# A change to a kernel

A Trainium2 kernel in Tile. Each change is traced through the code before it is run; then its result is given, and at the end why.

## The inputs

From the reference program:

~~~python
D_MODEL = 4096
BATCH = 1
SEQ = 256
DEPTH = 1
GRID_W = 64
CTX_LEN = 256
EXPAND = 2
MIX_W = EXPAND * D_MODEL
LRU_W = MIX_W // 2
POOL_W = MIX_W - LRU_W
LRU_HEADS = 16
LRU_HEAD_DIM = LRU_W // LRU_HEADS
CONV_W = 4
CONV_LEFT = 1
LRU_C = 8.0
POOL_WINDOWS = (2, 4, 8, 16)
POOL_GROUPS = len(POOL_WINDOWS)
POOL_GROUP_DIM = POOL_W // POOL_GROUPS
EPS = 1e-6
kernel_name = 'hybrid_rglru_pool_dit_block'
_drawn_inputs = setup_inputs
def setup_inputs(seed: int = 0) -> dict:
    key = jax.random.key(seed)
    ks = jax.random.split(key, 20)
    D = D_MODEL
    f32 = jnp.float32
    x = jax.random.normal(ks[0], (BATCH, SEQ, D), f32)
    c = jax.random.normal(ks[1], (BATCH, D), f32)
    ctx = jax.random.normal(ks[2], (BATCH, CTX_LEN, D), f32)
    c_ctx = jax.random.normal(ks[3], (D,), f32)
    w_ada = jax.random.normal(ks[4], (DEPTH, D, 3 * D), f32) * (0.5 * D ** -0.5)
    b_ada = 0.01 * jax.random.normal(ks[5], (DEPTH, 3 * D), f32)
    g_norm = 1.0 + 0.05 * jax.random.normal(ks[6], (DEPTH, D), f32)
    w_in = jax.random.normal(ks[7], (DEPTH, D, 2 * MIX_W), f32) * D ** -0.5
    conv_w = jax.random.normal(ks[8], (DEPTH, CONV_W, LRU_W), f32) * CONV_W ** -0.5
    conv_b = 0.01 * jax.random.normal(ks[9], (DEPTH, LRU_W), f32)
    a_target = jax.random.uniform(ks[10], (DEPTH, 2, LRU_W), f32, minval=0.9, maxval=0.999) ** (1.0 / LRU_C)
    lru_lambda = jnp.log(a_target) - jnp.log1p(-a_target)
    w_rgate = jax.random.normal(ks[11], (DEPTH, 2, LRU_HEADS, LRU_HEAD_DIM, LRU_HEAD_DIM), f32) * LRU_HEAD_DIM ** -0.5
    b_rgate = 0.01 * jax.random.normal(ks[12], (DEPTH, 2, LRU_W), f32)
    w_igate = jax.random.normal(ks[13], (DEPTH, 2, LRU_HEADS, LRU_HEAD_DIM, LRU_HEAD_DIM), f32) * LRU_HEAD_DIM ** -0.5
    b_igate = 0.01 * jax.random.normal(ks[14], (DEPTH, 2, LRU_W), f32)
    w_pool = jax.random.normal(ks[15], (DEPTH, POOL_GROUPS, POOL_GROUP_DIM, POOL_GROUP_DIM), f32) * POOL_GROUP_DIM ** -0.5
    b_pool = 0.01 * jax.random.normal(ks[16], (DEPTH, POOL_W), f32)
    pool_scale = 1.0 + 0.1 * jax.random.normal(ks[17], (DEPTH, POOL_W), f32)
    w_out = jax.random.normal(ks[18], (DEPTH, MIX_W, D), f32) * MIX_W ** -0.5
    g_final = 1.0 + 0.05 * jax.random.normal(ks[19], (D,), f32)
    return {'x': x, 'c': c, 'ctx': ctx, 'c_ctx': c_ctx, 'w_ada': w_ada, 'b_ada': b_ada,
            'g_norm': g_norm, 'w_in': w_in, 'conv_w': conv_w, 'conv_b': conv_b,
            'lru_lambda': lru_lambda, 'w_rgate': w_rgate, 'b_rgate': b_rgate,
            'w_igate': w_igate, 'b_igate': b_igate, 'w_pool': w_pool, 'b_pool': b_pool,
            'pool_scale': pool_scale, 'w_out': w_out, 'g_final': g_final}
def setup_inputs(seed=0):
    import zlib
    import numpy as np
    out = dict(_drawn_inputs(seed))
    spreads = {}
    factors = {'b_ada': 2.9,
     'g_norm': 2.701,
     'conv_b': 4.109,
     'b_rgate': 64.0,
     'b_igate': 64.0,
     'b_pool': 8.0,
     'pool_scale': 4.641}
    for name, (base, spread) in spreads.items():
        noise = np.random.default_rng([zlib.crc32(name.encode()), seed]).standard_normal(out[name].shape)
        drawn = base * np.exp(spread * noise) if base else spread * noise
        out[name] = __import__('jax').numpy.asarray(drawn.astype(out[name].dtype))
    for name, factor in factors.items():
        out[name] = (out[name] * factor).astype(out[name].dtype)
    return out
~~~

## The kernel

This version passes the check below.

~~~python
from contextlib import ExitStack
import concourse.bass as bass
import concourse.tile as tile
from concourse import bass_utils, mybir
from concourse._compat import with_exitstack
F32 = mybir.dt.float32
F32R = mybir.dt.float32r
AF = mybir.ActivationFunctionType
ALU = mybir.AluOpType
ADD, SUB, MUL = ALU.add, ALU.subtract, ALU.mult
P = 128
D = 4096
KT = D // P
T = 256
T2 = 2 * T
HEADS = 16
KEEP = 8
DELAY = 8
GATE3 = (0.04, 0.64)
GATE_FROM, GATE_END = 0.9, 0.99
SPILL_Y = 10
EPS = 1e-6
POOL_ADDS = 3
EARLY = 4
LRU_SPAN = 90
RAWB, HIB, LOB = 6, 4, 3
LOOK = 4
LOOK_A = 2
X_STEP = 4
SHARES = (16, 4, 12, 4, 0, 0, 0, 0, 0, 0, 0, 0)
CHUNKS = (2, 2, 4, 4, 4, 4, 4, 4, 4)
W = 1024
_VEC = {}
_n = 0
for _name, _cnt in (("b_ada", 96), ("g_norm", 32), ("conv_w", 128), ("conv_b", 32),
                    ("lam", 64), ("b_r", 64), ("b_i", 64), ("b_pool", 32),
                    ("pool_scale", 32), ("g_final", 32)):
    _VEC[_name] = (_n, _cnt)
    _n += _cnt
NVEC = _n
def spread(main, side, lo=0.0, hi=1.0):
    out, done, n = [], 0, len(main)
    a, b = lo * n, hi * n
    for i, m in enumerate(main):
        out.append(m)
        want = min(len(side), max(0, int((i + 1 - a) / (b - a) * len(side) + 1e-9)))
        while done < want:
            out.append(side[done])
            done += 1
    return out + side[done:]
@with_exitstack
def block_kernel(ctx, tc, xc, cvec, vecs, consts, w_ss, w_gate, w_xa, w_lat, w_pool, w_rec, w_out, out):
    nc = tc.nc
    act, dve, pe = nc.scalar, nc.vector, nc.tensor
    cpool = ctx.enter_context(tc.tile_pool(name="consts", bufs=1))
    spool = ctx.enter_context(tc.tile_pool(name="slots", bufs=61))
    tpool = ctx.enter_context(tc.tile_pool(name="temps", bufs=14))
    dram = ctx.enter_context(tc.tile_pool(name="spill", bufs=1, space=bass.MemoryType.DRAM))
    rawp = ctx.enter_context(tc.tile_pool(name="raw", bufs=RAWB))
    hip = ctx.enter_context(tc.tile_pool(name="hi", bufs=HIB))
    lop = ctx.enter_context(tc.tile_pool(name="lo", bufs=LOB))
    ps_mm = ctx.enter_context(tc.tile_pool(name="ps_mm", bufs=4, space=bass.MemoryType.PSUM))
    ps_2 = ctx.enter_context(tc.tile_pool(name="ps_2", bufs=2, space=bass.MemoryType.PSUM))
    def slot(name, dt=F32):
        return spool.tile([P, 512], dt, name=name, tag="s")
    def temp(name, dt=F32):
        return tpool.tile([P, 512], dt, name=name, tag="t")
    def mm_tile():
        return ps_mm.tile([P, 512], F32, name="mm", tag="mm")
    def wide_tile():
        return ps_2.tile([P, 1024], F32, name="wide", tag="wide")
    def load_raw(src):
        t = rawp.tile([P, W], F32, name="raw", tag="raw")
        nc.sync.dma_start(out=t, in_=src)
        return t
    def load_w(src, eng=None):
        raw = load_raw(src)
        hi = hip.tile([P, W], F32R, name="hi", tag="hi")
        act.copy(out=hi, in_=raw)
        lo = lop.tile([P, W], F32R, name="lo", tag="lo")
        (eng or dve).tensor_tensor(out=lo, in0=raw, in1=hi.bitcast(F32), op=SUB)
        return hi, lo
    def run(events):
        queues = {}
        for kind, look in (("w", LOOK), ("a", LOOK_A)):
            queues[kind] = [[e for e in events if e[0] == kind], [], 0, look]
        for e in events:
            if e[0] == "s":
                e[1]()
                continue
            for kind in ("w", "a"):
                q = queues[kind]
                q[2] += e[0] == kind
                while len(q[1]) < min(len(q[0]), q[2] + q[3]):
                    n = q[0][len(q[1])]
                    q[1].append(load_w(n[1], n[3]) if kind == "w" else load_raw(n[1]))
            q = queues[e[0]]
            r, q[1][q[2] - 1] = q[1][q[2] - 1], None
            e[2](r)
    def W_(src, f, eng=None):
        return ("w", src, f, eng)
    def A_(src, f):
        return ("a", src, f)
    def S_(f):
        return ("s", f)
    def split(hi, lo, src):
        act.copy(out=hi, in_=src)
        dve.tensor_tensor(out=lo, in0=src, in1=hi.bitcast(F32), op=SUB)
    cst = cpool.tile([P, 276], F32, name="cst")
    nc.sync.dma_start(out=cst, in_=consts)
    ident = cst[:, 0:4]
    sel = cst[:, 4:20].rearrange("p (v m) -> p v m", v=4)
    sel_r = cpool.tile([P, 4, 4], F32R, name="sel_r")
    act.copy(out=sel_r, in_=sel)
    inv_cnt = cst[:, 20:276].rearrange("p (g t) -> p g t", g=4)
    sc = temp("sc")[:, 0:2 * KT].rearrange("p (k v) -> p k v", v=2)
    nc.sync.dma_start(out=sc, in_=cvec)
    vec = cpool.tile([P, NVEC], F32, name="vec")
    ones = cpool.tile([P, P], F32, name="ones")
    nc.gpsimd.memset(ones, 1.0)
    def vcol(name, i):
        o = _VEC[name][0] + i
        return vec[:, o:o + 1]
    def vrange(name, a, b):
        o = _VEC[name][0]
        return vec[:, o + a:o + b]
    sig = temp("sig")[:, 0:2 * KT].rearrange("p (k v) -> p k v", v=2)
    act.activation(out=sig, in_=sc, func=AF.Sigmoid)
    sc6 = cpool.tile([P, KT, 6], F32, name="sc6")
    nc.gpsimd.memset(sc6, 0.0)
    dve.tensor_tensor(out=sc6[:, :, 2:4], in0=sc, in1=sig, op=MUL)
    act.activation(out=sig, in_=sig, func=AF.Sqrt)
    def rstd_of(ps, r, v, s):
        dve.tensor_scalar(out=v, in0=ps, scalar1=1.0 / D, scalar2=EPS, op0=MUL, op1=ADD)
        act.activation(out=s, in_=v, func=AF.Sqrt)
        dve.reciprocal(out=r, in_=s)
        dve.tensor_tensor(out=v, in0=v, in1=r, op=MUL)
        dve.tensor_tensor(out=v, in0=v, in1=r, op=MUL)
        dve.scalar_tensor_tensor(out=r, in0=v, scalar=-3.0, in1=r, op0=ADD, op1=MUL)
    colA = cpool.tile([P, KT, 2], F32, name="colA")
    colB = cpool.tile([P, KT, 2], F32, name="colB")
    gate = cpool.tile([P, KT], F32, name="gate")
    b1, gn, gf = vrange("b_ada", 32, 64), vrange("g_norm", 0, 32), vrange("g_final", 0, 32)
    NC = len(CHUNKS)
    chunk_kt, ss_base, xa_base = [], [0], [0]
    k0 = 0
    for n in CHUNKS:
        chunk_kt.append((k0, n))
        k0 += n
        ss_base.append(ss_base[-1] + n * 8)
        xa_base.append(xa_base[-1] + n * 4)
    def take_rows(rows_ps, nv, width):
        rb = temp("rows")
        act.copy(out=rb[0:nv, :width], in_=rows_ps[0:nv, :width])
        return rb
    def to_cols(rb, nv, width, dst):
        cols = mm_tile()
        nb = width // P
        for b in range(nb):
            pe.matmul(out=cols[:, nv * b:nv * b + nv], lhsT=rb[0:nv, b * P:(b + 1) * P], rhs=ident[0:nv, 0:nv],
                      start=True, stop=True)
        dst(cols[:, 0:nv * nb].rearrange("p (b v) -> p b v", v=nv))
    def finish_mod(c, shift, scale):
        k0, n = chunk_kt[c]
        def b3(ap):
            return ap.unsqueeze(2).broadcast_to([P, n, 2])
        A, B = colA[:, k0:k0 + n, :], colB[:, k0:k0 + n, :]
        dve.tensor_tensor(out=B, in0=shift, in1=b3(vrange("b_ada", k0, k0 + n)), op=ADD)
        dve.tensor_tensor(out=A, in0=scale, in1=b3(b1[:, k0:k0 + n]), op=ADD)
        dve.tensor_tensor(out=A, in0=A, in1=b3(gn[:, k0:k0 + n]), op=MUL)
    def accumulate(raw, j, width, k, accs, nv, part, fins, first, last):
        seg = raw[:, j * width:(j + 1) * width]
        for v in range(nv):
            s = sc6[:, k, 2 + v:3 + v]
            if first:
                dve.tensor_scalar(out=accs[v][:, :width], in0=seg, scalar1=s, scalar2=None, op0=MUL)
            elif not last:
                dve.scalar_tensor_tensor(out=accs[v][:, :width], in0=seg, scalar=s, in1=accs[v][:, :width],
                                         op0=MUL, op1=ADD)
            else:
                for h in range(width // part):
                    fin = temp("fin")
                    cut = slice(h * part, (h + 1) * part)
                    dve.scalar_tensor_tensor(out=fin[:, :part], in0=seg[:, cut], scalar=s, in1=accs[v][:, cut],
                                             op0=MUL, op1=ADD)
                    fins[h, v] = fin
    def ada_units(c):
        k0, n = chunk_kt[c]
        part = n * P
        width = 2 * part
        per = W // width
        nt = KT // per
        shared = [i for i in range(nt) if (i + 1) * SHARES[c] // nt > i * SHARES[c] // nt]
        own = [i for i in range(nt) if i not in shared]
        total = len(shared) * per * 2 + (8 if own else 0)
        st = {"n": 0}
        def product(lhsT, rhs):
            if st["n"] == 0:
                st["rows"] = mm_tile()
            pe.matmul(out=st["rows"][0:4, :part], lhsT=lhsT, rhs=rhs, start=(st["n"] == 0), stop=(st["n"] == total - 1))
            st["n"] += 1
        def unit(i):
            def f(raw):
                for j in range(per):
                    k = i * per + j
                    if i in shared:
                        for h in range(2):
                            o = j * width + h * part
                            product(sc6[:, k, 2 - 2 * h:6 - 2 * h], raw[:, o:o + part])
                        continue
                    first = i == own[0] and j == 0
                    if first:
                        st["accs"] = [wide_tile(), wide_tile()]
                        st["fin"] = {}
                    accumulate(raw, j, width, k, st["accs"], 2, part, st["fin"], first, i == own[-1] and j == per - 1)
            return A_(w_ss[ss_base[c] + i], f)
        def parts():
            st["parts"] = []
            for m in range(4 if own else 0):
                fin = st["fin"][m // 2, m % 2][:, :part]
                hi, lo = temp("finhi", F32R)[:, :part], temp("finlo", F32R)[:, :part]
                act.copy(out=hi, in_=fin)
                nc.gpsimd.tensor_tensor(out=lo, in0=fin, in1=hi.bitcast(F32), op=SUB)
                st["parts"].append((hi, lo))
        def rows():
            for m, (hi, lo) in enumerate(st["parts"]):
                product(sel_r[:, m, :], hi)
                product(sel_r[:, m, :], lo)
            st["rb"] = take_rows(st["rows"], 4, part)
        def cols():
            to_cols(st["rb"], 4, part, lambda cols: finish_mod(c, cols[:, :, 0:2], cols[:, :, 2:4]))
        return [unit(i) for i in range(nt)], S_(parts), S_(rows), S_(cols)
    def gate_units(grp):
        st = {}
        def unit(k):
            def f(raw):
                if k == 0:
                    st["accs"] = [wide_tile()]
                    st["fin"] = {}
                accumulate(raw, 0, W, k, st["accs"], 1, 512, st["fin"], k == 0, k == KT - 1)
            return A_(w_gate[grp, k], f)
        def rows():
            r = mm_tile()
            for h in range(2):
                pe.matmul(out=r[0:2, :], lhsT=sel[:, h, 0:2], rhs=st["fin"][h, 0], start=(h == 0), stop=(h == 1))
            st["rb"] = take_rows(r, 2, 512)
        def cols():
            o = grp * 8
            def dst(cols):
                g = gate[:, o:o + 8].rearrange("p (h b) -> p b h", h=2)
                bias = vrange("b_ada", 64 + o, 64 + o + 8).rearrange("p (h b) -> p b h", h=2)
                dve.tensor_tensor(out=g, in0=cols, in1=bias, op=ADD)
            to_cols(st["rb"], 2, 512, dst)
        return [unit(k) for k in range(KT)], S_(rows), S_(cols)
    hT = [None] * KT
    hc = [None] * KT
    def prep_h(k):
        def f():
            x = xt[k]
            if k >= CHUNKS[0]:
                dve.tensor_tensor(out=x, in0=x, in1=rstd, op=MUL)
            for v in range(2):
                xs = x[:, v * T:(v + 1) * T]
                act.activation(out=xs, in_=xs, func=AF.Identity, scale=colA[:, k, v:v + 1], bias=colB[:, k, v:v + 1])
            hi, lo = temp("hhi", F32R), temp("hlo", F32R)
            split(hi, lo, x)
            hc[k] = (hi, lo)
        return S_(f)
    def keep_h(k):
        def f():
            hi, lo = hc[k]
            t = slot("hT", F32R)
            act.copy(out=t[:, 0:T], in_=hi.bitcast(F32)[:, 0:T])
            act.copy(out=t[:, T:T2], in_=lo.bitcast(F32)[:, 0:T])
            hT[k] = t
            hc[k] = None
        return S_(f)
    acc = [None] * 32
    xa_sp = [None] * (2 * KEEP) + [dram.tile([P, 512], F32, name=f"xa_sp{o}") for o in range(2 * KEEP, 32)]
    ya_sp = [dram.tile([P, 512], F32, name=f"ya_sp{h}") for h in range(HEADS)]
    def xa_units(c):
        k0, n = chunk_kt[c]
        per = W // n // P
        def unit(i):
            def f(w):
                hi, lo = (t.rearrange("p (k m) -> p k m", k=n) for t in w)
                for j in range(per):
                    o = i * per + j
                    ps = mm_tile()
                    for k in range(n):
                        a, b = hc[k0 + k]
                        wh, wl = hi[:, k, j * P:(j + 1) * P], lo[:, k, j * P:(j + 1) * P]
                        pe.matmul(out=ps, lhsT=wh, rhs=a, start=(k == 0), stop=False)
                        pe.matmul(out=ps, lhsT=wh, rhs=b, start=False, stop=False)
                        pe.matmul(out=ps, lhsT=wl, rhs=a, start=False, stop=(k == n - 1))
                    if c == 0:
                        acc[o] = slot("acc")
                        act.copy(out=acc[o], in_=ps)
                    elif c < NC - 1 and o % 4 < POOL_ADDS:
                        part = temp("part")
                        act.copy(out=part, in_=ps)
                        nc.gpsimd.tensor_tensor(out=acc[o], in0=acc[o], in1=part, op=ADD)
                    else:
                        dve.tensor_tensor(out=acc[o], in0=ps, in1=acc[o], op=ADD)
                    if c == NC - 1 and o >= 2 * KEEP:
                        nc.sync.dma_start(out=xa_sp[o], in_=acc[o])
                        acc[o] = None
            return W_(w_xa[xa_base[c] + i], f, nc.gpsimd)
        return [unit(i) for i in range(32 // per)]
    s_neg = cpool.tile([P, 64], F32, name="s_neg")
    s_half = cpool.tile([P, 64], F32, name="s_half")
    def softplus():
        lam = vrange("lam", 0, 64)
        wk = temp("spw")
        neg, ab, sp, sn, q, q2, p = (wk[:, i * 64:(i + 1) * 64] for i in range(7))
        dve.tensor_scalar(out=neg, in0=lam, scalar1=-1.0, scalar2=None, op0=MUL)
        dve.tensor_tensor(out=ab, in0=lam, in1=neg, op=ALU.max)
        act.activation(out=sp, in_=ab, func=AF.Sigmoid)
        act.activation(out=sn, in_=ab, func=AF.Sigmoid, scale=-1.0)
        dve.scalar_tensor_tensor(out=q, in0=sp, scalar=2.0, in1=sn, op0=MUL, op1=ADD)
        dve.reciprocal(out=q, in_=q)
        dve.tensor_tensor(out=q, in0=q, in1=sn, op=MUL)
        dve.tensor_tensor(out=q2, in0=q, in1=q, op=MUL)
        dve.tensor_scalar(out=p, in0=q2, scalar1=2.0 / 19, scalar2=2.0 / 17, op0=MUL, op1=ADD)
        for m in (15, 13, 11, 9, 7, 5, 3, 1):
            dve.tensor_tensor(out=p, in0=p, in1=q2, op=MUL)
            dve.tensor_scalar(out=p, in0=p, scalar1=2.0 / m, scalar2=None, op0=ADD)
        dve.tensor_tensor(out=p, in0=p, in1=q, op=MUL)
        dve.tensor_scalar(out=neg, in0=neg, scalar1=0.0, scalar2=None, op0=ALU.max)
        dve.tensor_tensor(out=p, in0=p, in1=neg, op=ADD)
        dve.tensor_scalar(out=s_neg, in0=p, scalar1=-8.0, scalar2=None, op0=MUL)
        dve.tensor_scalar(out=s_half, in0=p, scalar1=4.0, scalar2=None, op0=MUL)
    ada = [ada_units(c) for c in range(NC)] + [([],)]
    xt = []
    first = ada[0][0] + list(ada[0][1:])
    def first_unit():
        e = first.pop(0)
        if e[0] == "s":
            e[1]()
        else:
            e[2](load_raw(e[1]))
    for k in range(KT):
        t = slot("x")
        nc.sync.dma_start(out=t, in_=xc[k])
        xt.append(t)
        if k == 0:
            ssq = temp("ssq")
            act.activation(out=ssq, in_=t, func=AF.Square)
        else:
            sq = temp("sq")
            act.activation(out=sq, in_=t, func=AF.Square)
            dve.tensor_tensor(out=ssq, in0=ssq, in1=sq, op=ADD)
        if k == 1:
            nc.sync.dma_start(out=vec, in_=vecs)
            dve.tensor_scalar(out=b1, in0=b1, scalar1=1.0, scalar2=None, op0=ADD)
            dve.tensor_scalar(out=gn, in0=gn, scalar1=-0.5, scalar2=None, op0=MUL)
            dve.tensor_scalar(out=gf, in0=gf, scalar1=-0.5, scalar2=None, op0=MUL)
        if k % X_STEP == X_STEP - 1 and len(first) > 2:
            first_unit()
    stat = mm_tile()
    pe.matmul(out=stat, lhsT=ones, rhs=ssq, start=True, stop=True)
    rstd = slot("rstd")
    rstd_of(stat, rstd, temp("v"), temp("s"))
    for k in range(CHUNKS[0]):
        dve.tensor_tensor(out=xt[k], in0=xt[k], in1=rstd, op=MUL)
    while first:
        first_unit()
    events = [prep_h(k) for k in range(CHUNKS[0])]
    early = 0
    for c in range(NC):
        main = xa_units(c)
        if c + 1 < NC:
            k1, n1 = chunk_kt[c + 1]
            preps = [prep_h(k) for k in range(k1, k1 + n1)]
            au, ap, ar, ac = ada[c + 1]
            au = au[early:]
            nxt = ada[c + 2][0]
            cut = len(nxt) // EARLY
            lag = [nxt[i * cut // 4:(i + 1) * cut // 4] for i in range(4)]
            keeps = [keep_h(k) for k in range(chunk_kt[c][0], k1)]
            events += spread(main, au + [ap] + lag[0] + [ar] + lag[1] + [ac] + lag[2] + preps[:2] + lag[3]) + keeps + preps[2:]
            early = cut
        else:
            events += main + [keep_h(k) for k in range(chunk_kt[c][0], KT)]
        if c == 1:
            events.append(S_(softplus))
    def lru_pieces(h):
        st = {}
        def conv(j):
            def f():
                if j == 0:
                    st["u"], st["hi"], st["lo"], st["ya"] = [], [], [], slot("ya")
                ct = 2 * h + j
                x = acc[ct]
                if x is None:
                    x = slot("xa")
                    nc.sync.dma_start(out=x, in_=xa_sp[ct])
                u = temp("u")
                act.activation(out=u, in_=x, func=AF.Identity, scale=vcol("conv_w", 32 + ct), bias=vcol("conv_b", ct))
                x3 = x.rearrange("p (s t) -> p s t", s=2)
                u3 = u.rearrange("p (s t) -> p s t", s=2)
                for tap, dst, src in ((0, slice(1, T), slice(0, T - 1)),
                                      (2, slice(0, T - 1), slice(1, T)),
                                      (3, slice(0, T - 2), slice(2, T))):
                    dve.scalar_tensor_tensor(out=u3[:, :, dst], in0=x3[:, :, src], scalar=vcol("conv_w", tap * 32 + ct),
                                             in1=u3[:, :, dst], op0=MUL, op1=ADD)
                hi, lo = temp("uhi", F32R), temp("ulo", F32R)
                split(hi, lo, u)
                st["u"].append(u)
                st["hi"].append(hi)
                st["lo"].append(lo)
            return S_(f)
        def gates(d):
            def f(w):
                wh, wl = (t.rearrange("p (g k m) -> p g k m", g=2, k=2) for t in w)
                st["ps"] = []
                for jo in range(2):
                    ps = wide_tile()
                    m = slice(jo * P, (jo + 1) * P)
                    for g in range(2):
                        o = ps[:, g * 512:(g + 1) * 512]
                        for k in range(2):
                            pe.matmul(out=o, lhsT=wh[:, g, k, m], rhs=st["hi"][k], start=(k == 0), stop=False)
                            pe.matmul(out=o, lhsT=wh[:, g, k, m], rhs=st["lo"][k], start=False, stop=False)
                            pe.matmul(out=o, lhsT=wl[:, g, k, m], rhs=st["hi"][k], start=False, stop=(k == 1))
                    st["ps"].append(ps)
            return W_(w_rec[h, d], f)
        def sigm(d, jo):
            def f():
                if jo == 0:
                    st["r"], st["i"], st["t"] = [], [], []
                ps = st["ps"][jo]
                col = d * 32 + 2 * h + jo
                r, i = temp("r"), temp("i")
                act.activation(out=r, in_=ps[:, 0:512], func=AF.Sigmoid, bias=vcol("b_r", col))
                act.activation(out=i, in_=ps[:, 512:1024], func=AF.Sigmoid, bias=vcol("b_i", col))
                dve.tensor_tensor(out=i, in0=i, in1=st["u"][jo], op=MUL)
                st["r"].append(r)
                st["i"].append(i)
            return S_(f)
        def expo(d):
            def f():
                for jo in range(2):
                    col = d * 32 + 2 * h + jo
                    t, r = temp("t"), st["r"][jo]
                    st["t"].append(t)
                    act.activation(out=t, in_=r, func=AF.Tanh, scale=s_half[:, col:col + 1])
                for jo in range(2):
                    col = d * 32 + 2 * h + jo
                    r = st["r"][jo]
                    act.activation(out=r, in_=r, func=AF.Exp, scale=s_neg[:, col:col + 1])
            return S_(f)
        def root(d):
            def f():
                for t in st["t"]:
                    act.activation(out=t, in_=t, func=AF.Sqrt)
            return S_(f)
        def scan(d, jo):
            def f():
                a, b, y = st["r"][jo], st["i"][jo], st["t"][jo]
                dst = st["ya"][:, jo * T:(jo + 1) * T]
                dve.scalar_tensor_tensor(out=y, in0=a, scalar=1.0, in1=y, op0=ADD, op1=MUL)
                dve.tensor_tensor(out=b, in0=b, in1=y, op=MUL)
                if d == 0:
                    dve.tensor_tensor_scan(out=y[:, T:T2], data0=a[:, T:T2], data1=b[:, T:T2], initial=0.0,
                                           op0=MUL, op1=ADD)
                    dve.tensor_tensor_scan(out=dst, data0=a[:, 0:T], data1=b[:, 0:T],
                                           initial=y[:, T2 - 1:T2], op0=MUL, op1=ADD)
                else:
                    dve.tensor_tensor_scan(out=y[:, ::-1], data0=a[:, ::-1], data1=b[:, ::-1], initial=0.0,
                                           op0=MUL, op1=ADD)
                    dve.tensor_tensor(out=dst, in0=dst, in1=y[:, 0:T], op=ADD)
                    if jo == 1:
                        nc.sync.dma_start(out=ya_sp[h], in_=st["ya"])
            return S_(f)
        def post(d):
            return [sigm(d, 0), sigm(d, 1), expo(d), root(d), scan(d, 0), scan(d, 1)]
        return [conv(0), conv(1)], [gates(0)] + post(0) + [gates(1)], post(1)
    def fold(ps, dst):
        tmp = temp("fold")
        act.copy(out=tmp[:, 0:T], in_=ps[:, T:T2])
        a, b = ps[:, 0:T], tmp[:, 0:T]
        if len(dst.shape) == 3:
            a = a.rearrange("p (r t) -> p r t", r=4)
            b = b.rearrange("p (r t) -> p r t", r=4)
        dve.tensor_tensor(out=dst, in0=a, in1=b, op=ADD)
    def block_units(srcs, rhs, evac):
        st = {}
        ng = len(srcs)
        def unit(i):
            def f(w):
                if i == 0:
                    st["ps"] = [mm_tile(), mm_tile()]
                hi, lo = (t.rearrange("p (k m) -> p k m", k=4) for t in w)
                for j in range(2):
                    ps = st["ps"][j]
                    for k in range(4):
                        a = rhs[4 * i + k]
                        first = i == 0 and k == 0
                        last = i == ng - 1 and k == 3
                        m = slice(j * P, (j + 1) * P)
                        pe.matmul(out=ps, lhsT=hi[:, k, m], rhs=a, start=first, stop=False)
                        pe.matmul(out=ps[:, 0:T], lhsT=lo[:, k, m], rhs=a[:, 0:T], start=False, stop=last)
                    if i == ng - 1:
                        evac(j, ps)
            return W_(srcs[i], f)
        return [unit(i) for i in range(ng)]
    yb = [None] * 16
    ya = [None] * 16
    pads = []
    def make_pads():
        for i in range(2):
            p = slot("pad")[:, 0:320].rearrange("p (r t) -> p r t", r=4)
            nc.gpsimd.memset(p, 0.0)
            pads.append(p)
    def pool_units(g):
        units = []
        z = [None] * 8
        win = 2 << g
        def evac_x(ct):
            def f(j, ps):
                pad = pads[j]
                mid = pad[:, :, 8:72]
                fold(ps, mid)
                cur, n, step = pad, 80, 1
                while step < win:
                    nxt = slot("pl")[:, 0:320].rearrange("p (r t) -> p r t", r=4)
                    n -= step
                    dve.tensor_tensor(out=nxt[:, :, 0:n], in0=cur[:, :, 0:n], in1=cur[:, :, step:step + n], op=ADD)
                    cur = nxt
                    step *= 2
                zf = slot("zf")[:, 0:T].rearrange("p (r t) -> p r t", r=4)
                o = 8 - win // 2
                cnt = inv_cnt[:, g:g + 1, :].broadcast_to([P, 4, 64])
                dve.tensor_tensor(out=zf, in0=cur[:, :, o:o + 64], in1=cnt, op=MUL)
                dve.tensor_tensor(out=zf, in0=zf, in1=mid, op=SUB)
                zz = slot("z", F32R)
                split(zz[:, 0:T], zz[:, T:T2], zf.rearrange("p r t -> p (r t)"))
                z[ct + j] = zz
            return f
        def evac_y(blk):
            def f(j, ps):
                ct = g * 8 + blk * 2 + j
                if j == 0:
                    yb[ct // 2] = slot("yb")
                dst = yb[ct // 2][:, j * T:(j + 1) * T]
                fold(ps, dst)
                dve.tensor_scalar(out=dst, in0=dst, scalar1=vcol("b_pool", ct), scalar2=vcol("pool_scale", ct),
                                  op0=ADD, op1=MUL)
            return f
        for blk in range(4):
            units += block_units([w_lat[g * 4 + blk, i] for i in range(8)], hT, evac_x(2 * blk))
        prods = []
        for blk in range(4):
            prods += block_units([w_pool[g, blk, i] for i in range(2)], z, evac_y(blk))
        return units, prods
    def gated_units(base, ymix, spilled):
        units = []
        def evac(blk):
            def f(j, ps):
                if j == 0 and spilled is not None:
                    ymix[blk] = slot("ya2") if blk < 12 else temp("ya3")
                    nc.sync.dma_start(out=ymix[blk], in_=spilled[blk])
                v, s = temp("gv"), temp("gs")
                fold(ps, v[:, 0:T])
                act.activation(out=s[:, 0:T], in_=v[:, 0:T], func=AF.Sigmoid)
                dst = ymix[blk][:, j * T:(j + 1) * T]
                dve.tensor_tensor(out=v[:, 0:T], in0=v[:, 0:T], in1=s[:, 0:T], op=MUL)
                dve.tensor_tensor(out=dst, in0=dst, in1=v[:, 0:T], op=MUL)
            return f
        for blk in range(16):
            units += block_units([w_lat[base + blk, i] for i in range(8)], hT, evac(blk))
        return units
    main, late = [], []
    for g in range(4):
        units, prods = pool_units(g)
        main += units[:DELAY] + late + units[DELAY:]
        late = prods
    units = gated_units(16, yb, None)
    main += units[:DELAY] + late + units[DELAY:] + gated_units(32, ya, ya_sp)
    rec = []
    prev = []
    for h in range(HEADS):
        conv, mid, post = lru_pieces(h)
        rec += conv + prev + mid
        prev = post
    rec += prev
    events.append(S_(make_pads))
    events += rec[:2]
    both = spread(main, rec[2:], 0.0, LRU_SPAN / 100)
    gu, gr, gc = gate_units(0)
    both = spread(both, gu, GATE_FROM, GATE_END)
    events += both[:-4] + [gr] + both[-4:-1] + [gc] + both[-1:]
    mix = [None] * 64
    def make_mix(n):
        def f():
            src = (yb + ya)[n]
            for j in range(2):
                t = slot("mix", F32R) if n < 30 else temp("mix2", F32R)
                split(t[:, 0:T], t[:, T:T2], src[:, j * T:(j + 1) * T])
                mix[2 * n + j] = t
        return S_(f)
    sums = {}
    ys = []
    y_sp = [dram.tile([P, 512], F32, name=f"y_sp{b}") for b in range(SPILL_Y)]
    def out_evac(blk):
        def f(j, ps):
            ct = 2 * blk + j
            if j == 0:
                xr = temp("xr")
                nc.sync.dma_start(out=xr.rearrange("p (k t) -> p k t", k=2),
                                  in_=xc[ct:ct + 2, :, 0:T].rearrange("k p t -> p k t"))
                ys.append(xr)
            y = ys[blk][:, j * T:(j + 1) * T]
            v = temp("ov")[:, 0:T]
            fold(ps, v)
            dve.scalar_tensor_tensor(out=y, in0=v, scalar=gate[:, ct:ct + 1], in1=y, op0=MUL, op1=ADD)
            if ct == 0:
                sums["s"] = temp("ssum")[:, 0:T]
                act.activation(out=sums["s"], in_=y, func=AF.Square)
            else:
                act.activation(out=v, in_=y, func=AF.Square)
                if ct < 30:
                    dve.tensor_tensor(out=sums["s"], in0=sums["s"], in1=v, op=ADD)
                else:
                    sums[ct] = v
            act.activation(out=y, in_=y, func=AF.Identity, scale=gf[:, ct:ct + 1])
            if j == 1 and blk < SPILL_Y:
                nc.sync.dma_start(out=y_sp[blk], in_=ys[blk])
        return f
    def warm_sqrt():
        t = temp("warm")[:, 0:1]
        act.activation(out=t, in_=ones[:, 0:1], func=AF.Sqrt)
    events += [make_mix(n) for n in range(4)] + [S_(warm_sqrt)]
    main = [block_units([w_out[blk, i] for i in range(16)], mix, out_evac(blk)) for blk in range(16)]
    pair = [u for two in zip(main[0], main[1]) for u in two]
    main = spread(pair, [make_mix(n) for n in range(4, 32)], 0.0, 28 / 32) + [u for m in main[2:] for u in m]
    side, held = [], []
    for grp in range(1, 4):
        gu, gr, gc = gate_units(grp)
        side += gu[:2] + held[:1] + gu[2:4] + held[1:] + gu[4:]
        held = [gr, gc]
    side += held
    events += spread(main, side, GATE3[0], GATE3[1])
    run(events)
    for blk in range(SPILL_Y):
        ys[blk] = slot("y")
        nc.sync.dma_start(out=ys[blk], in_=y_sp[blk])
    stat = mm_tile()
    for i, part in enumerate((sums["s"], sums[30], sums[31])):
        pe.matmul(out=stat[:, 0:T], lhsT=ones, rhs=part, start=(i == 0), stop=(i == 2))
    rf = temp("rf")[:, 0:T]
    rstd_of(stat[:, 0:T], rf, temp("v")[:, 0:T], temp("s")[:, 0:T])
    for blk in range(16):
        y = ys[blk].rearrange("p (k t) -> p k t", k=2)
        dve.tensor_tensor(out=y, in0=y, in1=rf.unsqueeze(1).broadcast_to([P, 2, T]), op=MUL)
        nc.sync.dma_start(out=out[2 * blk:2 * blk + 2].rearrange("k p t -> p k t"), in_=y)
def _cols(v):
    import numpy as np
    return np.ascontiguousarray(np.asarray(v).reshape(-1, P).T)
def _tiles(w, kt, cols):
    import numpy as np
    k, n = w.shape
    return w.reshape(k // (kt * P), kt, P, n // cols, cols).transpose(3, 0, 2, 1, 4)
def layout(i):
    import numpy as np
    a = {k: np.asarray(v) for k, v in i.items()}
    x, ctx = a["x"][0], a["ctx"][0]
    xc = np.concatenate([x.T.reshape(KT, P, T), ctx.T.reshape(KT, P, T)], axis=2)
    cvec = np.stack([_cols(a["c"][0]), _cols(a["c_ctx"])], axis=2)
    vecs = np.concatenate([_cols(a["b_ada"][0]), _cols(a["g_norm"][0]), _cols(a["conv_w"][0]), _cols(a["conv_b"][0]),
                           _cols(a["lru_lambda"][0]), _cols(a["b_rgate"][0]), _cols(a["b_igate"][0]),
                           _cols(a["b_pool"][0]), _cols(a["pool_scale"][0]), _cols(a["g_final"])], axis=1)
    consts = np.zeros((P, 276), np.float32)
    for v in range(4):
        consts[v, v] = 1.0
        consts[:, 4 + 5 * v] = 1.0
    t = np.arange(64)
    for g in range(4):
        w = 2 << g
        lo = np.maximum(t - w // 2, 0)
        hi = np.minimum(t + w - 1 - w // 2, 63) + 1
        consts[:, 20 + g * 64:20 + (g + 1) * 64] = (np.float32(1.0) / (hi - lo).astype(np.float32))[None, :]
    w_ada, w_in, w_o = a["w_ada"][0], a["w_in"][0], a["w_out"][0]
    ss, xa = [], []
    k0 = 0
    for n in CHUNKS:
        c0, c1 = k0 * P, (k0 + n) * P
        wd = n * P
        s = np.stack([w_ada[:, c0:c1], w_ada[:, D + c0:D + c1]], axis=1)
        per = W // (2 * wd)
        ss.append(s.reshape(KT // per, per, P, 2 * wd).transpose(0, 2, 1, 3).reshape(-1, P, W))
        xa.append(_tiles(w_in[c0:c1, 0:D], n, W // n).reshape(-1, P, W))
        k0 += n
    w_ss = np.concatenate(ss)
    w_xa = np.concatenate(xa)
    w_gate = np.ascontiguousarray(w_ada[:, 2 * D:].reshape(KT, P, 4, W).transpose(2, 0, 1, 3))
    lat = np.empty((48, 8, P, W), np.float32)
    for n, (c0, c1) in enumerate(((D, 2 * D), (3 * D, 4 * D), (2 * D, 3 * D))):
        lat[n * 16:(n + 1) * 16] = _tiles(w_in[:, c0:c1], 4, 256).reshape(16, 8, P, W)
    pool = np.stack([_tiles(a["w_pool"][0, g], 4, 256).reshape(4, 2, P, W) for g in range(4)])
    rec = np.stack([a["w_rgate"][0], a["w_igate"][0]], axis=2)
    rec = np.ascontiguousarray(rec.reshape(2, 16, 2, 2, P, 256).transpose(1, 0, 4, 2, 3, 5)).reshape(16, 2, P, W)
    wo = np.concatenate([w_o[D:], w_o[:D]], axis=0)
    wo = np.ascontiguousarray(_tiles(wo, 4, 256)).reshape(16, 16, P, W)
    r = dict(xc=xc, cvec=cvec, vecs=vecs, consts=consts, w_ss=w_ss, w_gate=w_gate, w_xa=w_xa, w_lat=lat,
             w_pool=pool, w_rec=rec, w_out=wo)
    return {k: np.ascontiguousarray(v) for k, v in r.items()}
def kernel(**inputs):
    import numpy as np
    import concourse.bacc as bacc
    from concourse.bass_utils import run_bass_kernel_spmd
    nc = bacc.Bacc("TRN2", target_bir_lowering=False, num_devices=1)
    arrays, args = {}, []
    for name, a in layout(inputs).items():
        arrays["in_" + name] = a
        args.append(nc.dram_tensor("in_" + name, a.shape, mybir.dt.from_np(a.dtype), kind="ExternalInput").ap())
    out = nc.dram_tensor("out_0", (KT, P, T), F32, kind="ExternalOutput").ap()
    with tile.TileContext(nc) as tc:
        block_kernel(tc, *args, out)
    r = run_bass_kernel_spmd(nc, [arrays], core_ids=[0])
    y = np.asarray(r.results[0]["out_0"])
    return np.ascontiguousarray(y.reshape(D, T).T).reshape(1, T, D)
~~~

## The check

Each version is built for the chip and then run in the instruction-level simulator with its race detector on. The run must end, and the outputs must be finite and agree with the reference within bounds. A version can fail by a data race, a semaphore race, a deadlock, NaN or inf, wrong values, a read of memory that it has not written, or a refusal by the build. The simulator fills memory that was never written with NaN and refuses most reads of bytes that still belong to an earlier tile. Tile gives a tile its slot at its first write; tiles of one tag take their slots in the order in which the code first writes them, while other ready work may be reordered; a deadlock over slots is found when the kernel is built.

## Change 1, to the kernel above

~~~diff
--- before.py
+++ after.py
@@ -20,7 +20,7 @@
 GATE_FROM, GATE_END = 0.9, 0.99
 SPILL_Y = 10
 EPS = 1e-6
-POOL_ADDS = 3
+POOL_ADDS = 4
 EARLY = 4
 LRU_SPAN = 90
 RAWB, HIB, LOB = 6, 4, 3
~~~

### Trace

1. The diff has one hunk. `POOL_ADDS` goes from 3 to 4. The constant is read once, in `xa_units`: `elif c < NC - 1 and o % 4 < POOL_ADDS:`. It touches the choice of path for `o % 4 == 3` in middle chunks: tag "t" (`temp("part")`, 14 slots), tag "mm" in PSUM (4 slots), the 32 `acc` slots of tag "s", and the queues of ACT, DVE and GpSimd.

2. Which trips change? `NC = len(CHUNKS) = 9`. At c = 0, `acc[o] = slot("acc")` with `act.copy` is unchanged. At c = 8, `c < NC - 1` is false, so `dve.tensor_tensor(out=acc[o], in0=ps, in1=acc[o], op=ADD)` stays for all o. For c = 1..7, o = 3, 7, ..., 31 (8 values per chunk, 56 in all) moves from the DVE add to `act.copy(out=part, in_=ps)` followed by `nc.gpsimd.tensor_tensor(out=acc[o], in0=acc[o], in1=part, op=ADD)`.

3. Is each operand legal? GpSimd cannot access PSUM, as the Trainium skill's PSUM page states. The GpSimd add reads `acc[o]` (SBUF, slot) and `part` (SBUF, temp) and writes `acc[o]` (SBUF). Only `act.copy` reads `ps`, and ScalarE may read PSUM in fp32. Shapes are [128, 512] F32 on every operand. The same three instructions already serve o % 4 = 0, 1, 2 with the same shapes, and nothing in them depends on o beyond the index.

4. Is the value the same? Formerly ps + acc in fp32; now a copy of ps in fp32 and acc + part. `part` is F32, so the copy does not round to a narrower type. ScalarE computes in fp32 and Copy does not use a fitted curve with loss at this level. GpSimd elementwise adds run in fp32. The sum differs at most by order of operands, which commutes.

5. Is `part` written before it is read, and is the slot held long enough? `part = temp("part")` takes its slot at the `act.copy` write, and the sole reader is the next line. Tile tracks the write-to-read dependency and the release after the GpSimd add. Does a later tile overwrite it early? Tag "t" has 14 slots, and a new tile waits for the release, which depends on all accessors.

6. Can the extra temps deadlock? Consider what is held in tag "t" during c = 1..7. `prep_h` holds `hhi`, `hlo` per k: 4 tiles for a chunk of 2, 8 for a chunk of 4. The event order is `spread(main, ... preps[:2] ...) + keeps + preps[2:]`, so in the main part of a chunk of 4 the current 8 are live, then the next chunk's `preps[:2]` add 4: 12 of 14.
The ada side also uses "t": `fin` (4), `finhi`/`finlo` (8), and `rows`.

7. When do those ada temps coexist with the h temps? From c + 1 >= 5, `SHARES[c]` is 0 or the units are all own until the table ends, so at each middle chunk `parts` takes 4 `fin`, then pairs. With 8 h tiles live, 4 `fin` make 12, then a `finhi`/`finlo` pair makes 14. After the split of m = 0, `fin` 0 is finished with, freeing one; the pair stays until `rows()`.
m = 1 needs two: live are 8 + 3 + 2 = 13, and only one is free. This would exceed 14 unless the slot counts are smaller.

8. Step 7 must be reconciled with passing code. Width is `2 * part` = 1024, and `wide_tile` holds shift and scale; `fin` has 2 × 2 = 4 entries, each [P, 512], so the 4 and the 8 stand. The allocation is by first write: `finhi` of m = 1 takes fin 0's slot, and fin 1's slot cannot serve `finlo` of m = 1, since fin 1's readers include that same `lo` subtraction.
The 13 live: one free for `finhi`, then `finlo` finds none with 8 h tiles held until the keeps. Does the count of held h tiles fall first? 9. The count of h tiles does not fall, but `finhi`/`finlo` of m = 0 are freed by `product(sel_r[:, m, :], hi)` in `rows()`. Those matmuls need only the m = 0 pair and the `rows` PSUM tile, and ready work may be reordered ahead. So the passing code survives if `rows` can get an "mm" slot while `finlo` of m = 1 waits. The question becomes how many "mm" tiles lie between `parts` and `rows`.

10. Run `spread` for c = 3: main has 16 units, each with two o. The side list is 24 `au` + `ap` + 2 + `ar` + 2 + `ac` + 2 + 2 preps + 2 = 37. After main unit 10, want = floor(11·37/16) = 25, so `ap` (25th) is emitted. After unit 11, want = 27; after unit 12, want = 30, so `ar` (28th) follows. Units 11 and 12 stand between them: o = 22, 23, 24, 25, four "mm" tiles. Chunk 4 has `SHARES` 0, so `st["rows"] = mm_tile()` is first written in `rows()`, after those four.

11. With 3, o = 23 (23 % 4 = 3) drains by DVE straight from PSUM without a temp, so its bank goes to `rows`. With 4, all four drain through `temp("part")`, whose first write is ordered after `finlo` of m = 1. All 4 "mm" slots stay held; `rows` gets none; its products never free the m = 0 pair; `finlo` never gets a slot. The 8 h tiles wait for later xa matmuls, which need "mm" slots too. The cycle closes.

12. Chunks 2 and 3 have shared units, so `rows` already owns a bank and escapes. From c = 3 on, the cycle has no exit in the printed lines. Legality and values raise no fault, and the slot cycle comes at build. The forecast is a deadlock over tags "t" and "mm".

Verdict before the run: it deadlocks (chance of passing: 10 in 100).

### Result

The version deadlocked.

~~~text
DeadlockException: Deadlock detected!
Tile hT_3210 (needed by I-3211, InstTensorCopy from kernel.py::273) is waiting for a slot of tag 's' of pool 'slots' (bufs=61); all of that tag's slots are held by acc_477, acc_486, acc_495, acc_504, acc_539, acc_548, acc_557, acc_566, acc_606, acc_615, acc_624, acc_633, acc_666, acc_675, acc_684, acc_693, acc_732, acc_741, acc_750, acc_759, acc_814, acc_823, acc_832, acc_841, acc_875, acc_884, acc_893, acc_902, acc_935, acc_944, acc_953, acc_962, hT_1545, hT_1548, hT_2388, hT_2391, hT_2394, hT_2397, hT_3207, hT_986, hT_989, x_215, x_220, x_225, x_230, x_241, x_246, x_251, x_256, x_267, x_272, [cut]
Tile finlo_2939 (needed by I-2941, InstTensorTensor from kernel.py::223) is waiting for a slot of tag 't' of pool 'temps' (bufs=14); all of that tag's slots are held by fin_2928, fin_2930, fin_2932, finhi_2934, finhi_2938, finlo_2935, hhi_2331, hhi_2376, hhi_2403, hhi_2410, hlo_2332, hlo_2377, hlo_2404, hlo_2411.
Tile mm_3036 (needed by I-3037, InstMatmult from kernel.py::200) is waiting for a slot of tag 'mm' (without tag= or offset=, a tile's tag is its name) of pool 'ps_mm' (bufs=4); all of that tag's slots are held by mm_2956, mm_2972, mm_3004, mm_3020.
Tile lo_3002 (needed by I-3003, InstTensorTensor from kernel.py::81) is waiting for a slot of tag 'lo' (without tag= or offset=, a tile's tag is its name) of pool 'lo' (bufs=3); all of that tag's slots are held by lo_2840, lo_2890, lo_2954.
Tile hi_3057 (needed by I-3058, InstTensorCopy from kernel.py::79) is waiting for a slot of tag 'hi' (without tag= or offset=, a tile's tag is its name) of pool 'hi' (bufs=4); all of that tag's slots are held by hi_2838, hi_2888, hi_2952, hi_3000.
Tile raw_3317 (needed by I-3318, InstDMACopy from kernel.py::74) is waiting for a slot of tag 'raw' (without tag= or offset=, a tile's tag is its name) of pool 'raw' (bufs=6); all of that tag's slots are held by raw_2998, raw_3055, raw_3105, raw_3154, raw_3233, raw_3279.
[cut]
~~~

## Trying a fix

Steps 9 to 12 found it: `mm_3036` is the late `rows` tile, blocked by four undrained `mm` tiles; its products alone release the first pair for which `finlo_2939` waits among 14 temps. Issuing each pair's products inside `parts()` claims that bank first and keeps `POOL_ADDS = 4`.

~~~diff
--- before.py
+++ after.py
@@ -216,5 +216,4 @@
             return A_(w_ss[ss_base[c] + i], f)
         def parts():
-            st["parts"] = []
             for m in range(4 if own else 0):
                 fin = st["fin"][m // 2, m % 2][:, :part]
@@ -222,9 +221,7 @@
                 act.copy(out=hi, in_=fin)
                 nc.gpsimd.tensor_tensor(out=lo, in0=fin, in1=hi.bitcast(F32), op=SUB)
-                st["parts"].append((hi, lo))
-        def rows():
-            for m, (hi, lo) in enumerate(st["parts"]):
                 product(sel_r[:, m, :], hi)
                 product(sel_r[:, m, :], lo)
+        def rows():
             st["rb"] = take_rows(st["rows"], 4, part)
         def cols():
~~~

The `rows` bank is now first written before o = 22, and the `mm` tiles ahead of it drain through temps ordered before the fins. The peak in tag "t" is 8 h tiles, 4 `fin` and one pair, exactly 14; the products then free that pair. Product order and count are unchanged. The risk is the zero margin in temps and the `rows` bank held longer, leaving three for the xa sums, as chunks 2 and 3 already manage. Chance of passing: 87 in 100.

The patched version passed the check.

The run confirms that the patched order builds and passes with `POOL_ADDS = 4`; it was not run on a chip. It does not prove the peak of exactly 14 or test a smaller margin. The patch cures the fault and keeps the whole change. It gives up an overlap: the products no longer follow the xa matmuls of the units between `parts` and `rows`, and in the all-own chunks the `rows` bank is held from `parts` on.

## Why change 1 failed

The deciding rule is the one stated with the check: tiles of one tag are first written in code order. A slot returns only after its tile's last access. A `part` written later in the code therefore cannot pass an earlier temp that is still waiting, even when its own PSUM tile is ready to drain.

With `POOL_ADDS = 3`, o = 23 took `dve.tensor_tensor(out=acc[o], in0=ps, in1=acc[o], op=ADD)`, which needs no temp, so one bank could come free outside the temp queue.

On a chip. The build stops while the instructions are being ordered, so no program exists and nothing reaches a chip.

The trace in hindsight. Steps 9 to 11 decided it. The message shows the waits for 't' and for the `rows` bank; that `part` queues behind the waiting `finlo` follows from the code order. The 37 side events, `ap` at 25 and `ar` at 28 recount correctly.

Step 7 sets the start one chunk late in "From c + 1 >= 5": `SHARES[4]` is already 0, so the all-own chunks start at c + 1 = 4, as step 10 uses; `range(4 if own else 0)` makes the four parts in chunks 1 to 3 as well. Step 7 also says "`parts` takes 4 `fin`"; `accumulate` writes them. Step 3 counts "three instructions" on the rerouted path; there are two, the copy and the GpSimd add.

Step 12 is false in "From c = 3 on, the cycle has no exit": at c = 7 `lag` is empty, the side list has 29 events, and only one unit, two 'mm' tiles, lies between `ap` and `ar`, so banks can remain for `rows`.

The result settles the doubt left in step 8. The patched version passes with all four residues still on GpSimd, which bears out the place of the products as the point to mend.

To carry over. When a PSUM drain is rerouted through a temp, list the temps already waiting in that tag and count the PSUM tiles written between them and the matmul that frees them. If those tiles fill the PSUM pool, every one now drains through that tag, and the matmul's own output tile does not yet hold a bank, the slots form a cycle.
